# A change to a kernel

A Trainium2 kernel in raw Bass. Each change is traced through the code before it is run; then its result is given, and at the end why.

## The inputs

From the reference program:

~~~python
D_MODEL = 1024
BATCH = 1
SEQ = 256
DEPTH = 2
GRID_W = 64
CTX_LEN = 256
HEAD_DIM = 64
N_SLOTS = D_MODEL // HEAD_DIM
CONV_CH = D_MODEL // 2
CONV_W = 3
NA_HEADS = N_SLOTS // 2
NA_ROWS = 8
NA_COLS = 16
SWA_HEADS = N_SLOTS // 2
SWA_KV_HEADS = max(1, SWA_HEADS // 4)
SWA_WINDOW = 128
BLOCK = 128
DIFF_HEADS = N_SLOTS // 4
D_FF = 256 * math.ceil(8 * D_MODEL / 3 / 256)
N_EXPERTS = 8
TOP_K = 2
D_FF_EXPERT = D_FF // 2
ROPE_THETA = 10000.0
EPS = 1e-6
NEG = -1e30
N_EVEN = (DEPTH + 1) // 2
N_ODD = DEPTH // 2
NA_W = NA_HEADS * HEAD_DIM
EV_Q = 3 * CONV_CH + NA_W
EV_KV = 2 * NA_W
EV_OUT = CONV_CH + NA_W
C_Q = SWA_HEADS * HEAD_DIM
C_KV = SWA_KV_HEADS * HEAD_DIM
D_QK = DIFF_HEADS * 2 * HEAD_DIM
D_V = DIFF_HEADS * 2 * HEAD_DIM
OD_Q = C_Q + D_QK
OD_KV = 2 * C_KV + D_QK + D_V
OD_OUT = C_Q + D_V
NORM_EPS = 1e-6
D_FF_2 = 2816
CONV_CH_2 = 1024
CONV_WIDTH = 31
SSM_D_INNER = 1024
SSM_HEAD_DIM = 64
SSM_HEADS = SSM_D_INNER // SSM_HEAD_DIM
SSM_GROUPS = 2
def setup_inputs(seed=0):
    out = dict(first_inputs(seed))
    for name, value in second_inputs(seed + 1).items():
        if name != "x":
            out[name + "_2"] = value
    return out
def setup_inputs(seed=0):
    import zlib
    import numpy as np
    out = dict(_drawn_inputs(seed))
    spreads = {}
    factors = {'ev_q_g': 8.0,
     'ev_k_g': 8.0,
     'ev_rpb': 8.0,
     'od_cq_g': 8.0,
     'od_ck_g': 8.0,
     'od_sink': 8.0,
     'od_dq_g': 6.592,
     'od_dk_g': 3.808,
     'od_lam_q1': 2.892,
     'od_lam_k2': 4.086,
     'od_subln_g': 3.364,
     'conv_dw_b_2': 2.708,
     'conv_ln_b_2': 5.211,
     'ssm_conv_b_2': 3.173}
    for name, (base, spread) in spreads.items():
        noise = np.random.default_rng([zlib.crc32(name.encode()), seed]).standard_normal(out[name].shape)
        drawn = base * np.exp(spread * noise) if base else spread * noise
        out[name] = jnp.asarray(drawn.astype(out[name].dtype))
    for name, factor in factors.items():
        out[name] = (out[name] * factor).astype(out[name].dtype)
    return out
~~~

## The kernel

This version passes the check below. Parts that the changes do not touch are left out, as marked.

~~~python
from contextlib import ExitStack
import concourse.bass as bass
from concourse import mybir
import numpy as np
F32 = mybir.dt.float32
F32R = mybir.dt.float32r
ACT = mybir.ActivationFunctionType
ALU = mybir.AluOpType
AX = mybir.AxisListType
P = 128
TOK = 256
NT = TOK // P
D = 1024
KD = D // P
N = 512
HD = 64
# ... lines 17 to 21 left out
EXPERTS = 8
# ... lines 23 to 29 left out
        self.turn = None
# ... lines 31 to 35 left out
def twice(count, ahead):
    if count.turn is None:
        return 2 * count.n + ahead
    return count.turn * (2 * count.per) + (2 * count.n + ahead)
# ... lines 40 to 51 left out
        self.eng, self.sem, self.plan, self.key, self.n = eng, sem, plan, key, 0
    def put(self, ins, name=None):
        ins.then_inc(self.sem, 1)
        self.n += 1
        for each in name if isinstance(name, tuple) else (name,):
            if each:
                self.plan["new"][each] = (self.key, self.n)
        return ins
    def link(self, ins, name=None):
        self.put(ins, name)
        self.eng.wait_ge(self.sem, self.n)
# ... lines 63 to 66 left out
    after = (i[:, None] > i[None, :]) * 1.0
# ... lines 68 to 73 left out
    before = np.broadcast_to((e[None, :] < e[:, None]).reshape(1, -1) * 1.0, (P, EXPERTS * EXPERTS))
    iota = np.broadcast_to(np.arange(TOK + 1) * 1.0, (P, TOK + 1))
    base = np.concatenate([ident, upto, after, lat, ctx, before, pick, iota], 1)
# ... lines 77 to 97 left out
def program(nc, a, out, plan):
# ... lines 99 to 102 left out
    def sem(name):
        if name not in sems:
            sems[name] = ctx.enter_context(nc.semaphore(name))
        return sems[name]
# ... lines 107 to 114 left out
    xhi = sb("xhi", [P, KD, TOK], F32R)
    xlo = sb("xlo", [P, KD, TOK], F32R)
    tmp = sb("tmp", [P, NT, D])
# ... lines 118 to 122 left out
    ident, upto, after = kb[:, 0:P], kb[:, P:2 * P], kb[:, 2 * P:3 * P]
    pick_lat, pick_ctx = kb[:, 3 * P:4 * P], kb[:, 4 * P:5 * P]
    before = kb[:, 5 * P:5 * P + 64]
# ... lines 126 to 133 left out
    negm = sb("negm", [P, 64])
    den = sb("den", [P, 64])
    mhalf = sb("mhalf", [P, 96])
    few = sb("few", [P, 16])
    seed, epsc, onec, sublng, lame = few[:, 0:2], few[:, 2:3], few[:, 3:4], few[:, 4:5], few[:, 5:9]
# ... lines 139 to 161 left out
    R_E = region("e", p=([P, 2, NT, 6 * N], F32), qT=([P, 4, 2 * TOK], F32), kT=([P, 4, 2 * TOK], F32),
# ... lines 163 to 175 left out
    R_M = region("m", hhi=([P, FT, TOK], F32R), hlo=([P, FT, TOK], F32R), xmhi=([P, NT, D], F32R),
# ... lines 177 to 181 left out
    QKV = 4608
    R_A = region("a", p=([P, NT, QKV], F32), qT=([P, 12, TOK], F32), kT=([P, 12, TOK], F32),
                 dist=([P, NT, TOK], F32R), dil=([P, 3, NT, TOK], F32R), slope=([P, 8, P], F32R),
                 one=([P, P], F32R))
    psum = [ctx.enter_context(nc.psum_tensor(f"bank{i}", [P, N], F32)) for i in range(8)]
# ... lines 187 to 226 left out
        def after(self, name):
            if not plan["dry"]:
                key, n = old[name]
                self.eng.wait_ge(sem(f"{key}_done"), n)
# ... lines 231 to 233 left out
    class Split:
# ... lines 235 to 243 left out
        def half(self, j):
            if self.r.turn is None and self.r.n >= self.total:
                return
            slot, s = self.r.n % RAWS, (2 * self.r.n + j) % 4
            rows, n = 2, N
            if self.r.turn is None and self.r.n in self.shapes:
                rows, n = self.shapes[self.r.n][j], self.shapes[self.r.n][2]
            part, whole = raw[slot][:, 2 * j:2 * j + rows, 0:n], whi[s][:, 0:rows, 0:n]
            if self.high:
                halved = self.r.turn is None and self.r.n == self.halved
                if halved and j == 0:
                    self.eng.wait_ge(sem("first_half"), 16)
                if j == int(halved):
                    v = 16 * (self.r.n // RAWS + 1)
                    if self.r.turn is not None:
                        v = self.r.turn * (16 * self.r.per // RAWS) + v
                    self.eng.wait_ge(sem(f"raw_in{slot}"), v)
                if 2 * self.r.n + j >= 4:
                    self.eng.wait_ge(sem("w_used"), twice(self.r, j - 3))
                nc.scalar.activation(whole, part, ACT.Copy).then_inc(sem("w_hi"), 1)
            else:
                self.eng.wait_ge(sem("w_hi"), twice(self.r, j + 1))
                nc.vector.tensor_tensor(wlo[s][:, 0:rows, 0:n], part, whole.bitcast(F32), ALU.subtract)\
                    .then_inc(sem("w_lo"), 1)
        def step(self, between=None, urgent=False):
            ahead = self.until is None or self.r.n < self.until
            if ahead and not urgent:
                self.half(0)
            self.used.n += 1
            if between:
                self.eng.wait_ge(sem("w_used"), twice(self.used, 0))
                between()
            if ahead and urgent:
                self.half(0)
            if ahead:
                self.half(1)
                self.r.n += 1
            if self.beside:
                self.beside(self.steps)
                self.steps += 1
# ... lines 284 to 289 stand in the diff
                self.r.n += 1
        def first(self):
            self.until = None
# ... lines 293 to 296 left out
    class Use:
# ... lines 298 to 301 left out
        def between_tiles(self, work):
            self.amid = work
        def tile_by_tile(self, xh, xl, k0, kt, n, banks, start, stop, mark=None):
            cut = 1 if kt == 2 else 2
            for t, bank in enumerate(banks):
# ... lines 307 to 310 left out
                for j, (b0, b1) in enumerate(((0, cut), (cut, kt))):
                    s = (2 * self.r.n + j) % 4
                    if t == 0:
                        self.eng.wait_ge(sem("w_lo"), twice(self.r, j + 1))
# ... lines 315 to 320 left out
                    if t == len(banks) - 1:
                        ins.then_inc(sem("w_used"), 1)
# ... lines 323 to 325 left out
        def unit(self, xh, xl, k0, kt, n, banks, start, stop):
# ... lines 327 to 329 left out
            for j, (b0, b1) in enumerate(((0, cut), (cut, kt))):
                s = (2 * self.r.n + j) % 4
                self.eng.wait_ge(sem("w_lo"), twice(self.r, j + 1))
# ... lines 333 to 351 left out
                ins.then_inc(sem("w_used"), 1)
# ... lines 353 to 368 left out
                            ins.then_inc(sem("w_used"), 1)
# ... lines 370 to 438 left out
        def pair(self, n, former, also=None, later=None):
# ... lines 440 to 487 left out
        def pair(self, n, former, tile, roots=None):
# ... lines 489 to 501 left out
        def down(self, f, post=None):
# ... lines 503 to 542 left out
        def down(self, f, post=None):
# ... lines 544 to 568 left out
    row_root = lambda t: ss[:, 92 + t:93 + t]
    def dense(side, post=None, roots=None):
# ... lines 571 to 593 left out
        def after(self, *names):
            for name in names:
                if plan["dry"]:
                    continue
                key, n = old[name]
                self.eng.wait_ge(sem(f"{key}_done"), n)
    def blocks(cols_, order):
        return [b if isinstance(b, tuple) else (b, min(N, cols_ - b)) for b in (order or range(0, cols_, N))]
# ... lines 602 to 604 left out
    def project_load(ld, w, k, cols_, first=0, extra=None, order=None):
# ... lines 606 to 609 left out
    def project_pe(e, s, xs, cols_, tag, extra=None, order=None, by_tile=False):
        for i, (c, n) in enumerate(blocks(cols_, order)):
            if e.outs.n >= 3:
                e.eng.wait_ge(sem("out_done"), e.outs.n - 2)
            total = sum(k for _, _, k in xs)
            done = 0
            for xh, xl, k in xs:
                for k0 in range(0, k, 4):
                    banks = (G, U, O)[e.outs.n % 3]
                    if by_tile and c + N >= cols_ and done + 4 == total:
                        s.tile_by_tile(xh, xl, k0, 4, n, banks, done == 0, True, "tile_out")
                    else:
                        s.unit(xh, xl, k0, 4, n, banks, done == 0, done + 4 == total)
                    done += 4
            e.outs.n += 1
            if extra:
                extra(i)
    def project_act(e, s, k, cols_, to, extra=None, post=None, order=None, scale=None, roots=None, held=False):
        narrow_units(s, k, cols_, order)
        for i, (c, n) in enumerate(blocks(cols_, order)):
            banks = (G, U, O)[e.outs.n % 3]
            def take():
                if post:
                    post(c // N, banks)
                    e.eng.sem_inc(sem("out_done"), 1)
                    return
                if roots and i == 0:
                    roots()
                for t in range(NT):
                    ins = nc.scalar.activation(to(t, c, n), banks[t][:, 0:n], ACT.Copy,
                                               scale=scale(t) if scale else 1.0)
                ins.then_inc(sem("out_done"), 1)
            for u in range(k // P // 4):
                if post and c + N >= cols_ and u == k // P // 4 - 1:
# ... lines 644 to 661 stand in the diff
            if extra:
                extra(i)
    def tiled(dep, t):
        return dep + str(t) if dep.endswith(":h") else dep
    def rms_act(e, src, tag, *deps):
# ... lines 667 to 695 left out
        banks = norm_banks(e, norm_kind(tag))
# ... lines 697 to 716 left out
    def norm_dve(e, src, tag, to=None, between=None):
# ... lines 718 to 731 left out
        banks = norm_banks(e, norm_kind(tag))
# ... lines 733 to 748 left out
        banks = turn_banks(e, tag, posted)
# ... lines 750 to 756 left out
        for t, half in ahead:
# ... lines 758 to 765 left out
        s.needs[(0, 0)] = lambda: e.after(f"{tag}:x00")
        s.needs[(1, 0)] = second_tile
        s.needs[(0, 4)] = second_half
        s.needs[(1, 4)] = lambda: e.after(f"{tag}:x11")
    def raw_act(e, s, tag, of, gain_, posted):
        banks = turn_banks(e, tag, posted)
# ... lines 772 to 793 left out
        banks = turn_banks(e, tag, posted)
# ... lines 795 to 854 left out
        for n, (row, to) in enumerate(vec_sums(p)):
# ... lines 856 to 890 left out
        f.down(FF, also=lambda c, n: inside_ffn_pe(e, f, (FF1, IN_O0)[st], c, n))
# ... lines 892 to 922 left out
        e.eng.wait_ge(sem("out_done"), outs + c + 1)
# ... lines 924 to 933 left out
        e.eng.wait_ge(sem("out_done"), outs + c + 1)
# ... lines 935 to 943 left out
    def resid_dve(e, hh, tag, outs=None, banks=GATES):
        e.after(tag + ":gate")
        if outs is not None:
            e.eng.wait_ge(sem("out_done"), outs)
# ... lines 948 to 999 left out
    LATE = {(0, 0): ({0: [6], 1: [7], 2: [8], 3: [9]}, 4), (0, 1): ({0: [4], 1: [5], 2: [10], 3: [11]}, None)}
    late_rows = tmp[:, :, :].rearrange("p t d -> p (t d)")
    def late(l, st, chunk_, turn_=None):
        chunks, turn_at = LATE[l, st]
        def extra(i):
            for c in chunks.get(i, ()):
                chunk_(c)
            if turn_ and i == turn_at:
                turn_()
        return extra
# ... lines 1010 to 1020 left out
            e.eng.wait_ge(sem("out_done"), e.outs.n - 2)
# ... lines 1022 to 1040 left out
                e.eng.wait_ge(sem("out_done"), 2)
# ... lines 1042 to 1047 left out
        e.eng.wait_ge(sem("out_done"), 4)
# ... lines 1049 to 1052 left out
            e.eng.wait_ge(sem("out_done"), e.outs.n - 1)
# ... lines 1054 to 1056 left out
    def mod_chunk_act(e, s, c):
        bank = (G, U, O)[e.outs.n % 3][0]
        part, c0 = c // 2, c * N % D
        to = {0: mr[0:4, c0:c0 + N], 1: mr[0:4, D + c0:D + c0 + N], 2: gates[0:4, 0, c0:c0 + N],
              3: late_rows[0:4, c0:c0 + N], 4: late_rows[0:4, D + c0:D + c0 + N],
              5: gates[0:4, 1, c0:c0 + N]}[part]
        def take():
            nc.scalar.activation(to, bank[0:4, :], ACT.Copy).then_inc(sem("out_done"), 1)
        s.step()
        s.step(take)
        e.outs.n += 1
# ... lines 1068 to 1075 left out
    def first_norm_act(e, half):
        banks = norm_banks(e, "first")
        scale, shift = modulated(0, 0, 0)
# ... lines 1079 to 1087 left out
    def mod_columns_dve(e, i, gain, cols_, name, bank=None):
# ... lines 1089 to 1091 left out
        for st in range(2):
            e.link(nc.vector.scalar_tensor_tensor(out=scal[:, i, :, st], in0=mod[:, 2 * i + 1, :, st],
                                                  scalar=1.0, in1=gain, op0=ALU.add, op1=ALU.mult), name)
    def mod_dve(e, s):
        for n, c in enumerate(EARLY):
# ... lines 1097 to 1101 left out
                early_columns_dve(e, 0)
            elif n == 2:
# ... lines 1104 to 1109 stand in the diff
        got = EARLY_COLS[half][:, 0:32].rearrange("p (a k s) -> p a k s", a=2, s=2)
        for i in range(2):
            e.link(nc.vector.tensor_copy(mod[:, i, ks, :], got[:, i, ks, :]))
        for st in range(2):
# ... lines 1114 to 1121 left out
    class Early:
# ... lines 1123 to 1142 left out
        def cut_dve(self, e, s, r):
            e.after(f"{self.tag}:xe{r}")
            e.eng.wait_ge(sem("w_used"), twice(s.used, 0))
# ... lines 1146 to 1158 left out
    def scores_of(it, i):
        bank, n, adds = SC[i % 2], it["n"], it["adds"]
        ins = nc.tensor.matmul(bank[:, 0:n], it["q"], it["k"], start=True, stop=not adds)
        for j, (l_, r_) in enumerate(adds):
            ins = nc.tensor.matmul(bank[:, 0:r_.shape[-1]], l_, r_, start=False, stop=j == len(adds) - 1)
        return ins
# ... lines 1165 to 1169 left out
    def turned_over(it, u, row):
# ... lines 1171 to 1177 stand in the diff
        def scores(i):
            if ready:
                ready(e, i)
            if i >= 2:
                e.eng.wait_ge(sem("exp_done"), base + i - 1)
# ... lines 1183 to 1194 stand in the diff
                e.eng.wait_ge(sem("probT_done"), tb + i - 1)
            if turn:
                turn(e, i)
            turned_over(items[i], i, prob[i % 2]).then_inc(sem("prob_turned"), 1)
            if i >= 1:
                outputs(i - 1)
            if aside:
                aside(e, i)
        outputs(last - 1)
    def attn_dve(e, base, items, every=None, tb=None):
        tb = base if tb is None else tb
        def take(i):
            e.eng.wait_ge(sem("prob_turned"), tb + i + 1)
            if i >= 2:
                e.eng.wait_ge(sem("out_ready"), tb + i - 1)
            n = items[i]["n"]
            nc.vector.tensor_copy(probT[i % 2][:, 0:n], PT[i % 2][:, 0:n]).then_inc(sem("probT_done"), 1)
        for i, it in enumerate(items):
            e.eng.wait_ge(sem("scores"), base + i + 1)
            nc.vector.tensor_reduce(negm[:, i:i + 1], SC[i % 2][:, 0:it["n"]], AX.X, ALU.max, negate=True)\
                .then_inc(sem("max_done"), 1)
            if i >= 1:
                take(i - 1)
# ... lines 1218 to 1226 stand in the diff
            if i >= 2:
                e.eng.wait_ge(sem("prob_turned"), tb + i - 1)
            nc.scalar.activation(prob[i % 2][:, 0:it["n"]], SC[i % 2][:, 0:it["n"]], ACT.Exp,
                                 bias=negm[:, i:i + 1], accum_out=den[:, i:i + 1]).then_inc(sem("exp_done"), 1)
    def odd_first_pe(e, items):
# ... lines 1232 to 1234 left out
        for i in range(2):
            e.after(f"ckT{i}")
            scores_of(items[i], i).then_inc(sem("scores"), 1)
    def odd_attn_pe(e, s, base, items):
        last, place = len(items), odd_places(items)
        def scores(i):
            if i == FIRST_PAIR:
                e.after("dlT", "dkT")
            e.eng.wait_ge(sem("exp_done"), base + i - 1)
            scores_of(items[i], i).then_inc(sem("scores"), 1)
        def outputs(i):
# ... lines 1246 to 1248 left out
            product_of(items[i], place[i]).then_inc(sem("out_ready"), 1)
# ... lines 1250 to 1259 left out
        for i in range(last):
            if i + 2 < last:
                scores(i + 2)
            if i == 0:
                e.eng.wait_ge(sem("out_done"), e.outs.n)
            if i == last - 1:
                break
            if i in place:
                turn_over(i)
                if waiting is not None:
# ... lines 1270 to 1280 left out
            e.eng.wait_ge(sem("scores"), base + i + 1)
# ... lines 1282 to 1295 left out
                e.eng.wait_ge(sem("out_ready"), base + u - 1)
# ... lines 1297 to 1314 left out
    def paired(ap, half):
        return ap.rearrange("p (j s d) -> p j s d", s=2, d=HD)[:, :, half, :]
    def over(col_ap, heads, width):
        return col_ap.rearrange("p (h o) -> p h o", o=1).broadcast_to([P, heads, width])
    p_e, qT, kT, cT = R_E["p"], R_E["qT"], R_E["kT"], R_E["cT"]
# ... lines 1320 to 1326 left out
        items = []
# ... lines 1328 to 1342 left out
    EV_ORDER = [c * N for c in (3, 4, 0, 1, 2, 5)]
# ... lines 1344 to 1350 left out
    def even_pool(e):
# ... lines 1352 to 1356 left out
        for hd in range(NA_H):
            if hd >= 2:
                e.eng.wait_ge(sem("scores"), 2 * (hd - 1))
# ... lines 1360 to 1397 left out
    def even_ctx_dve(e, i, outs):
        if i < NT:
            if i == 0:
                e.eng.wait_ge(sem("out_done"), outs)
            gated_dve(e, 0, i)
        if i == 2:
# ... lines 1404 to 1411 stand in the diff
                e.after("convT0")
            for b in range(2 * (i - 17), 2 * (i - 17) + 2):
                conv_tile_dve(e, 0, b)
    def odd_zeros_dve(e, st):
        e.after(f"qT_ps{st}")
        e.link(nc.vector.memset(p_e[0:HD, st, :, 1536:2048], 0.0), f"odd zeros{st}")
    def even_lat_act(e, i, outs):
# ... lines 1419 to 1424 left out
        if i in (6, 7):
            if i == 6:
                e.eng.wait_ge(sem("out_done"), outs + 3)
            even_squares_act(e, 0, i - 6)
    def even_ctx_act(e, i, outs):
        if i == 4:
            even_q_out(e, 0, T)
        if i == 6:
            e.eng.wait_ge(sem("out_done"), outs + 3)
# ... lines 1434 to 1438 left out
        if i in (12, 16):
# ... lines 1440 to 1447 stand in the diff
                c = (b % 2) * TOK + t * P
                ins = nc.tensor.transpose(banks[b // 2][:, c:c + P], src(t)[:, at + b * P:at + b * P + P], ident)
        return ins
    def even_ctx_pe(e, i):
        rows_ = lambda st: lambda t: p_e[:, st, t, :]
# ... lines 1453 to 1464 left out
        if i == 4:
            e.after("convT0", "qk_e:1")
            e.put(turn_pairs(T, rows_(1), 2048), "kT_ps1")
            e.eng.wait_ge(sem("out_done"), e.outs.n - 1)
# ... lines 1469 to 1496 left out
    def conv_tile_dve(e, st, b, to=None, gate=None):
        to = xf if to is None else to
# ... lines 1499 to 1517 left out
        e.eng.wait_ge(sem("out_ready"), base + n_items)
# ... lines 1519 to 1526 left out
    def heads_out_pe(e, tag, rows_=lambda t: tmp[:, t, :]):
        e.after(tag + ":o")
        for b in range(4):
            for t in range(NT):
                c = (b % 2) * TOK + t * P
                ins = nc.tensor.transpose(psum[6 + b // 2][:, c:c + P], rows_(t)[:, b * P:b * P + P], ident)
        e.put(ins, tag + ":oT_ps")
# ... lines 1534 to 1554 left out
        s.needs[2] = between
# ... lines 1556 to 1571 left out
            ins.then_inc(sem("out_done"), 2)
# ... lines 1573 to 1581 left out
            e.eng.wait_ge(sem("out_done"), e.outs.n)
# ... lines 1583 to 1598 left out
        items = []
# ... lines 1600 to 1611 left out
        items = []
# ... lines 1613 to 1637 left out
        e.link(nc.vector.scalar_tensor_tensor(out=c, in0=c, scalar=lame[:, 0:1], in1=den[:, n - 1:n],
                                              op0=ALU.mult, op1=ALU.mult))
        own, other = rows4[(i - 1) % 4], rows4[i % 4]
        e.put(nc.vector.scalar_tensor_tensor(out=other, in0=other, scalar=c, in1=own,
                                             op0=ALU.mult, op1=ALU.add), f"merged{i}")
# ... lines 1643 to 1727 left out
            e.eng.wait_ge(sem("out_done"), outs + 2)
# ... lines 1729 to 1738 left out
            e.eng.wait_ge(sem("out_done"), outs + 2)
# ... lines 1740 to 1751 left out
            e.eng.wait_ge(sem("out_done"), outs)
# ... lines 1753 to 1763 left out
            e.eng.wait_ge(sem("out_done"), outs + 2)
# ... lines 1765 to 1828 left out
        e.eng.wait_ge(sem("out_done"), e.outs.n)
# ... lines 1830 to 1884 left out
        e.eng.wait_ge(sem("out_ready"), base + odd_places(items)[W_LAST[half]] + 1)
# ... lines 1886 to 1903 left out
            e.eng.wait_ge(sem("w_used"), twice(s.used, 0))
            odd_values_act(e, e.outs.n - 1, 1).then_inc(sem("out_done"), 1)
# ... lines 1906 to 1944 left out
        e.eng.wait_ge(sem("out_ready"), base + odd_places(items)[(D_HALF, len(items) - 1)[half]] + 1)
# ... lines 1946 to 1983 left out
    mhi, mlo, xmhi, xmlo, ohi, olo, sel, selT, mask, kept, turn, order, slot_of, weight, share, ids = R_M.values()
# ... lines 1985 to 1996 left out
        s.until = s.used.n + ahead
# ... lines 1998 to 2072 left out
        e.link(nc.vector.scalar_tensor_tensor(out=kept[:, 0, :], in0=O[0][:, 64:72], scalar=float(EXPERTS),
                                              in1=kept[:, 1, :], op0=ALU.mult, op1=ALU.add))
# ... lines 2075 to 2131 left out
        banks = G
# ... lines 2133 to 2143 left out
        for banks, rows in ((G, xmhi), (T, xmlo)):
# ... lines 2145 to 2154 left out
        for banks, x_ in ((G, xhi), (T, xlo)):
# ... lines 2156 to 2362 left out
        def post(c, banks, done=None):
# ... lines 2364 to 2378 left out
        def post(c, banks, done=None):
# ... lines 2380 to 2398 left out
        e.link(nc.vector.scalar_tensor_tensor(out=h[:, t, part], in0=y[:, t, part], scalar=ss[:, t:t + 1],
                                              in1=h[:, t, part], op0=ALU.mult, op1=ALU.add),
               (f"{tag}:h{t}{half}", tag + ":h"))
# ... lines 2402 to 2430 left out
    HY_ORDER = [c * N for c in (2, 3, 0, 1, 6, 7, 8, 4, 5)]
# ... lines 2432 to 2864 left out
    def dil_cut_dve(e, t):
        part = lambda ap: ap[:, 0:4, t * P:t * P + P]
        e.after(f"att_a:oT{t}")
        e.link(nc.vector.tensor_copy(part(xhi), part(xf)))
        e.put(nc.vector.tensor_tensor(part(xlo), part(xf), part(xhi).bitcast(F32), ALU.subtract), f"cat_a:x{t}")
    def dil_aside_pe(e, i):
        if i == A_TURN:
            dil_turn_pe(e, 0, PT[(i - 1) % 2])
# ... lines 2873 to 2879 stand in the diff
            dil_turn_act(e, 0, PT[(A_TURN - 1) % 2])
    def dil_out_pe(e, s):
        def ready(t):
            if t:
                dil_turn_pe(e, 1, psum[6])
            e.after(f"cat_a:x{t}")
        s.tiles_apart(xhi, xlo, N, [(G, U, O)[(e.outs.n + c) % 3] for c in range(2)], ready)
        e.outs.n += 2
    p_a, qTa, kTa, dist, dil, slope, one = (R_A[n] for n in ("p", "qT", "kT", "dist", "dil", "slope", "one"))
# ... lines 2889 to 2906 left out
    def raw_out(gi):
        return (y if gi < 4 else hc)[:, (gi % 4) // 2, (gi % 2) * N:(gi % 2) * N + N]
# ... lines 2909 to 2918 left out
    def dil_act(e, i):
# ... lines 2920 to 2925 left out
        if i == 5:
            for hd in range(8):
                e.put(nc.scalar.activation(slope[:, hd, :], ident, ACT.Copy, scale=2.0 ** -(hd + 1)), "masks")
        if i % 2 == 0 and 4 <= i < 4 + 2 * 6:
            r = i // 2 - 2
# ... lines 2931 to 2936 stand in the diff
                    e.put(nc.scalar.activation(flat3(kTa[:, at:at + 2, :]), T[b][:, :], ACT.Copy), f"dilqk{r}")
                    continue
                e.put(nc.scalar.activation(flat3(qTa[0:HD, at:at + 2, :]), T[b][0:HD, :], ACT.Copy, scale=HD ** -0.5))
                e.put(nc.scalar.activation(odd_rows[r][HD:P, 2 * b * TOK:2 * b * TOK + 2 * TOK], T[b][HD:P, :], ACT.Copy,
                                           scale=HD ** -0.5), f"dilqk{r}")
    def dil_pe(e, i):
        if 1 <= i <= 6:
            r = i - 1
            e.eng.wait_ge(sem("out_done"), e.outs.n - 1)
            if r:
                e.after(f"dilqk{r - 1}")
            for b in range(4):
                for t in range(NT):
# ... lines 2950 to 2957 stand in the diff
                if i == at:
                    part(e, base, 0)
            if i in (31, 32, 34):
                merge_scale_dve(e, 0, (31, 32, 34).index(i))
            if i in (35, 36):
                merge_add_dve(e, 0, i - 34, raw_out(0))
            if i == A_TURN + 4:
                dil_cut_dve(e, 0)
        def raw_take(gi):
            e.eng.wait_ge(sem("out_ready"), TURNED4 + 8 * gi + 8)
            for half in range(2):
                e.link(nc.vector.tensor_copy(paired(raw_out(gi), half),
                                             paired(psum[4 + 2 * (gi % 2) + half][:, :], half)), f"raw{gi}")
        return every, raw_take
    grp = lambda ap, t, g: ap[:, (t * 3 + g) * 8:(t * 3 + g) * 8 + 8]
# ... lines 2973 to 2990 left out
    def merge_scale_dve(e, t, g):
        part = raw_out(t * 3 + g)
        e.link(nc.vector.tensor_tensor(heads(part), heads(part), over(grp(negm, t, g), 8, HD), ALU.mult))
    def merge_add_dve(e, t, g, to):
        former = raw_out(t * 3) if g == 1 else to
        e.link(nc.vector.tensor_tensor(to, former, raw_out(t * 3 + g), ALU.add), f"att_a:o{t}")
# ... lines 2997 to 3006 stand in the diff
               f"weight exps{t}")
    p_ctx = [p_e[:, 1, t, 0:2 * D] for t in range(NT)]
    halves_of = lambda ap: lambda t: ap[:, t * D:t * D + D]
    dead = p_e[:, 0, :, :].rearrange("p t c -> p (t c)")
# ... lines 3011 to 3015 left out
    def context_conv_pe(e, s):
# ... lines 3017 to 3024 left out
        def extra(i):
# ... lines 3026 to 3044 left out
    def ff0_pe(e, s):
# ... lines 3046 to 3051 left out
        def extra(i):
# ... lines 3053 to 3085 left out
    def inside_ffn_pe(e, f, x, c, n):
        if c == 0 and n in (2, 4):
            if n == 2:
# ... lines 3089 to 3094 stand in the diff
    TURNED4 = 56
    STAGES = plan["stop"]
    def on(n):
        return STAGES >= n
    with ctx:
        block = ctx.enter_context(nc.Block())
        @block.sync
        def _(sp):
            ld = Load(sp)
            mod_load(ld, 0, EARLY)
            for st in range(2):
                project_load(ld, a["ev_w_in"][0], D, 6 * N, extra=late(0, st, lambda c: mod_load(ld, 0, (c,))),
                             order=EV_ORDER)
# ... lines 3108 to 3189 left out
        def _(act):
# ... lines 3191 to 3194 left out
            for name in ("silu_done", "turned_hi"):
                act.sem_inc(sem(name), 1)
            s.first()
# ... lines 3198 to 3220 stand in the diff
                    dense_mod_act(e, f, st)
                s.with_(None)
            if on(3):
                act.sem_inc(sem("out_done"), 2)
# ... lines 3225 to 3241 left out
            if on(5):
                roots = lambda tag: lambda: e.after(f"{tag}:root0", f"{tag}:root1")
# ... lines 3244 to 3248 left out
                project_act(e, s, D, HYB - SSM_H, lambda t, c, n: p_h[:, t, c:c + n], scale=row_root,
                            roots=roots("in_h"), order=HY_ORDER)
# ... lines 3251 to 3255 left out
            if on(6):
                for tag, l, g_, of, posted in (("a1", 0, 4, "rh", "proj"), ("b0", 1, 0, "ra1", "ffn")):
                    raw_act(e, s, tag, of, lambda k: gain_b2(l, g_)[:, k:k + 1], posted)
# ... lines 3259 to 3267 stand in the diff
                raw_act(e, s, "b1", "rat", lambda k: gain_b2(1, 4)[:, k:k + 1], "proj")
                dense(f, post_act(e, s, "rb1"), roots("b1"))
        @block.vector
        def _(dve):
# ... lines 3272 to 3275 left out
            for name in ("product_ready", "turned_lo", "y_done"):
                dve.sem_inc(sem(name), 1)
            s.first()
            mod_dve(e, s)
            for st in range(2):
                if st == 0:
# ... lines 3282 to 3300 stand in the diff
                    if i in (8, 10):
# ... lines 3302 to 3304 left out
                            context_gated_dve(e, (i - 8) // 2)
# ... lines 3306 to 3311 stand in the diff
                project_dve(e, s, D, D)
                s.with_(None)
# ... lines 3314 to 3319 stand in the diff
                    dense_mod_dve(e, f, st)
# ... lines 3321 to 3338 left out
            if on(5):
                roots = lambda tag: lambda: e.after(f"{tag}:root0", f"{tag}:root1")
# ... lines 3341 to 3351 left out
            if on(6):
                for i, (tag, l, g_, of, posted) in enumerate((("a1", 0, 4, "rh", "proj"), ("b0", 1, 0, "ra1", "ffn"))):
# ... lines 3354 to 3363 stand in the diff
                project_dve(e, s, D // 2, D, post=lambda c, banks, done=None: rat(c, banks, done) if done
                            else e.link(rat(c, banks)))
                raw_dve(e, s, "b1", "rat", lambda k: gain_b2(1, 4)[:, k:k + 1], "proj")
                dense(f, post_dve(e, "rb1", 5), roots("b1"))
                resid2_dve(e, "rb1", 1, 1)
        @block.tensor
        def _(pe):
            e = Engine(pe, "pe")
            s = Use(pe)
            f = FfnPe(pe, s)
# ... lines 3374 to 3379 stand in the diff
                    s.needs[2] = lambda: last_early_pe(e)
                chunks = late_pe(e, s, 0, st)
                def also(i):
                    if st == 0 and i == 4:
                        e.after("in_e1:xe1")
# ... lines 3385 to 3405 stand in the diff
                    follow(e, s, f"ff{st}")
                    dense_mod_pe(e, f, st)
                    resid_pe(e, f"res_f{st}", (pick_lat, pick_ctx)[st], 1)
            if on(3):
                e.outs.n += 2
                e.after("in_o0:xe1")
                for st, n in enumerate((OW, OW - OQ)):
                    follow(e, s, f"in_o{st}")
                    def also(i):
                        if st:
                            odd_q_pe(e, i)
                            if i == 1:
                                s.needs[6] = lambda: s.between_tiles(lambda: odd_first_pe(e, O_ITEMS))
                        elif i == 0:
                            pe.wait_ge(sem("y_done"), f.ys.n)
                        elif i in (2, 3):
                            IN_O1.turn_pe(e, i - 2)
# ... lines 3423 to 3438 left out
            if on(6):
                for tag, of, posted in (("a1", "rh", "proj"), ("b0", "ra1", "ffn")):
# ... lines 3441 to 3452 stand in the diff
def kernel(**inputs):
# ... lines 3454 to 3477 left out
~~~

## The check

Each version is built for the chip and then run in the instruction-level simulator with its race detector on. The run must end, and the outputs must be finite and agree with the reference within bounds. A version can fail by a data race, a semaphore race, a deadlock, NaN or inf, wrong values, a read of memory that it has not written, or a refusal by the build. The simulator fills memory that was never written with NaN and refuses most reads of bytes that still belong to an earlier tile. The race detector takes semaphore waits and drains, with what follows from them, as order. Queue order serves between TensorE's matmuls and transposes, except in the row-tile case below; on another engine it does not order a compute instruction's write after an earlier compute instruction's read, whatever the distance. It also counts as data races, when nothing orders them, two engines on one PSUM bank and 32-partition quadrant, reads included; two matmuls from different row tiles of one tiling mode into one bank and quadrant; and two Pool instructions in which different Q7 cores both read or both write the same 16 partitions, the cores being counted from each operand's start partition. A wait on an engine's compute instruction covers its earlier compute instructions. Most reads of SBUF or PSUM bytes last written under another tensor's name are refused, padding included.

## Change 1, to the kernel above

~~~diff
--- before.py
+++ after.py
@@ -284,6 +284,9 @@
         def last(self, work):
             self.used.n += 1
             work(lambda: self.eng.wait_ge(sem("w_used"), twice(self.used, 0)))
+        def open_step(self):
+            self.half(0)
+            self.used.n += 1
         def late(self, j):
             self.half(j)
             if j == 1:
@@ -644,18 +647,25 @@
                     s.last(lambda done: post(1, banks, done))
                     e.eng.sem_inc(sem("out_done"), 1)
                     continue
-                mine = u == k // P // 4 - 1 and not (held and i == len(blocks(cols_, order)) - 1)
-                s.step(take if mine else None)
+                final = held and u == k // P // 4 - 1 and i == len(blocks(cols_, order)) - 1
+                if final and s.until is None:
+                    s.open_step()
+                    continue
+                s.step(take if u == k // P // 4 - 1 and not final else None)
             e.outs.n += 1
             if extra:
                 extra(i)
-    def project_dve(e, s, k, cols_, extra=None, post=None, order=None):
+        return lambda t: nc.scalar.activation(to(t, c, n), banks[t][:, 0:n], ACT.Copy, scale=scale(t) if scale else 1.0)
+    def project_dve(e, s, k, cols_, extra=None, post=None, order=None, opened=False):
         narrow_units(s, k, cols_, order)
         for i, (c, n) in enumerate(blocks(cols_, order)):
             banks = (G, U, O)[e.outs.n % 3]
             for u in range(k // P // 4):
                 if post and c + N >= cols_ and u == k // P // 4 - 1:
                     s.last(lambda done: post(1, banks, done))
+                    continue
+                if opened and u == k // P // 4 - 1 and i == len(blocks(cols_, order)) - 1:
+                    s.open_step()
                     continue
                 s.step((lambda: post(c // N, banks)) if post and u == k // P // 4 - 1 else None)
             e.outs.n += 1
@@ -1104,6 +1114,8 @@
                 cut_x(e, "in_e0", range(2), lambda b: f"in_e0:xf{2 * b + 1}")
         early_columns_dve(e, 1)
         cut_x(e, "in_e0", range(2, 4), lambda b: f"in_e0:xf{2 * b + 1}")
+    def exp_table_act(e):
+        e.put(nc.scalar.activation(few[:, 15:16], onec, ACT.Exp))
     def early_columns_dve(e, half):
         e.after(f"mod0:cols{half}")
         ks = slice(4 * half, 4 * half + 4)
@@ -1171,7 +1183,13 @@
         for k in range(it["n"] // P):
             ins = nc.tensor.transpose(PT[u % 2][:, k * P:k * P + P], row[:, k * P:k * P + P], ident)
         return ins
-    def attn_pe(e, base, items, ready, *deps, turn=None, aside=None, tb=None):
+    def attn_first_pe(e, items, ready, *deps):
+        e.after(*deps)
+        for i in range(2):
+            if ready:
+                ready(e, i)
+            scores_of(items[i], i).then_inc(sem("scores"), 1)
+    def attn_pe(e, base, items, ready, *deps, turn=None, aside=None, tb=None, begun=False):
         e.after(*deps)
         last = len(items)
         tb = base if tb is None else tb
@@ -1183,12 +1201,15 @@
             scores_of(items[i], i).then_inc(sem("scores"), 1)
         def outputs(i):
             e.eng.wait_ge(sem("probT_done"), tb + i + 1)
+            if begun and i == 0:
+                e.eng.wait_ge(sem("out_done"), e.outs.n)
             if items[i].get("o_free"):
                 items[i]["o_free"](e)
             product_of(items[i], i).then_inc(sem("out_ready"), 1)
-        scores(0)
+        if not begun:
+            scores(0)
         for i in range(last):
-            if i + 1 < last:
+            if i + 1 < last and not (begun and i == 0):
                 scores(i + 1)
             e.eng.wait_ge(sem("exp_done"), base + i + 1)
             if i >= 2:
@@ -1218,9 +1239,15 @@
             if every:
                 every(i)
         take(len(items) - 1)
-    def attn_act(e, base, items, also=None, tb=None):
+    def attn_act(e, base, items, also=None, tb=None, values=None, used=None):
         tb = base if tb is None else tb
         for i, it in enumerate(items):
+            if values and i == 0:
+                e.eng.wait_ge(sem("scores"), base + 1)
+                e.put(values(0))
+            if values and i == 2:
+                e.eng.wait_ge(sem("w_used"), twice(used, 0))
+                values(1).then_inc(sem("out_done"), 1)
             if also:
                 also(i)
             e.eng.wait_ge(sem("max_done"), base + i + 1)
@@ -1404,8 +1431,8 @@
             e.put(nc.vector.memset(cT[:, :, 0:1], 0.0))
             e.link(nc.vector.memset(cT[:, :, TOK + 1:TOK + 2], 0.0), "pads")
             e.link(nc.vector.memset(qT[HD:P, :, :], 0.0), "even zeros")
-        if i == 5:
-            odd_zeros_dve(e, 0)
+        if i in (5, 16):
+            odd_zeros_dve(e, i // 16)
         even_heads_dve(e, 1, i)
         if i in (17, 18):
             if i == 17:
@@ -1440,8 +1467,8 @@
             (conv_u_act, conv_g_act)[i // 16](e, 0, T)
         if i == 18:
             even_k_out(e, 1)
-        if i == 19:
             even_q_out(e, 1, (G, U, O)[(outs + 10) % 3])
+            exp_table_act(e)
     def turn_pairs(banks, src, at):
         for b in range(4):
             for t in range(NT):
@@ -2873,7 +2900,10 @@
     def dil_before_turn_pe(e, i):
         if i == A_TURN + 1:
             e.after("att_a:oT0")
-    def dil_also_act(e, i):
+    DIL_HI, DIL_LO = 4, 5
+    def dil_also_act(e, s, i):
+        if i == DIL_HI:
+            s.late(1)
         if i == 30:
             merge_act(e, 0)
         if i == A_TURN + 2:
@@ -2931,6 +2961,8 @@
             e.after(f"dilT{r}")
             if r == 0:
                 e.after("qa zeros")
+            if r == 5:
+                exp_table_act(e)
             for b in range(2):
                 at = 4 * (r % 3) + 2 * b
                 if r >= 3:
@@ -2950,8 +2982,10 @@
                     c, at = (b % 2) * TOK + t * P, r * N + b * P
                     ins = nc.tensor.transpose(T[b // 2][:, c:c + P], p_a[:, t, at:at + P], ident)
             e.put(ins, f"dilT{r}")
-    def dil_every(e, base):
+    def dil_every(e, s, base):
         def every(i):
+            if i == DIL_LO:
+                s.late(1)
             if i >= 9 and (i - 9) % 8 == 0:
                 raw_take((i - 9) // 8)
             for at, part in ((27, merge_low_dve), (30, merge_share_dve)):
@@ -2997,10 +3031,15 @@
     def merge_dve(e, base):
         merge_low_dve(e, base, 1)
         merge_share_dve(e, base, 1)
-        for g in range(3):
+        for g in range(2):
             merge_scale_dve(e, 1, g)
-            if g:
-                merge_add_dve(e, 1, g, tmp[:, 1, 0:N])
+        merge_add_dve(e, 1, 1, tmp[:, 1, 0:N])
+        e.eng.wait_ge(sem("out_ready"), TURNED4 + len(A_ITEMS))
+        share = grp(negm, 1, 2).rearrange("p (j s) -> p j s", s=2)
+        for half in range(2):
+            e.link(nc.vector.tensor_tensor(paired(raw_out(5), half), paired(psum[6 + half][:, :], half),
+                                           share[:, :, half:half + 1].broadcast_to([P, 4, HD]), ALU.mult))
+        merge_add_dve(e, 1, 2, tmp[:, 1, 0:N])
     def merge_act(e, t):
         e.after(f"merge low{t}")
         e.link(nc.scalar.activation(negm[:, 24 * t:24 * t + 24], negm[:, 24 * t:24 * t + 24], ACT.Exp),
@@ -3089,6 +3128,7 @@
                 e.eng.wait_ge(sem("silu_done"), f.pairs.at(0))
             x.turn_pe(e, n // 4)
     E_ITEMS = [even_items(0), free_gates(even_items(1))]
+    EV_STEPS = 2 * (len(EV_ORDER) + sum(len(c) for c in LATE[0, 1][0].values()))
     LATE_HI, LATE_LO = (1, 2, 3, 5), (5, 7, 9, 11)
     O_ITEMS, A_ITEMS = odd_items(), dilated_items()
     ATT0 = [0, 16, 32, 48, 64]
@@ -3198,23 +3238,30 @@
             mod_act(e, s)
             for st in range(2):
                 s.with_(lambda i, outs=e.outs.n: (even_lat_act, even_ctx_act)[st](e, i, outs))
-                project_act(e, s, D, 6 * N, lambda t, c, n: p_e[:, st, t, c:c + n],
-                            late(0, st, lambda c: mod_chunk_act(e, s, c)), order=EV_ORDER)
+                s.until = s.used.n + EV_STEPS if st else None
+                values = project_act(e, s, D, 6 * N, lambda t, c, n: p_e[:, st, t, c:c + n],
+                                     late(0, st, lambda c: mod_chunk_act(e, s, c)), order=EV_ORDER, held=st == 1)
             s.with_(None)
             for st in range(2):
                 def squares(i):
-                    if st and i in LATE_HI:
+                    if i in LATE_HI:
                         s.late(LATE_HI.index(i) % 2)
                     if st and i in (4, 6):
                         e.after("res_e0:h")
                         FF0.squares_act(e, (i - 4) // 2)
-                attn_act(e, ATT0[st], E_ITEMS[st], squares)
+                attn_act(e, ATT0[st], E_ITEMS[st], squares, values=None if st else values, used=s.used)
                 s.until = None
                 heads_out_act(e, f"att_e{st}")
+                if st:
+                    act.sem_inc(sem("out_done"), 1)
+                    e.outs.n += 1
                 s.with_(lambda i, outs=e.outs.n: (context_conv_act, ff0_act)[st](e, i, outs))
                 s.until = None if st else s.r.n + 2
                 project_act(e, s, D, D, lambda t, c, n: y[:, t, c:c + n])
                 s.with_(None)
+                if st:
+                    act.sem_inc(sem("out_done"), 2)
+                    e.outs.n += 2
             if on(2):
                 for st in range(2):
                     s.with_(lambda i: inside_ffn_act(e, (FF1, IN_O0)[st], ("res_e1:h", "res_f0:h")[st], i))
@@ -3259,9 +3306,10 @@
                     dense(f, post_act(e, s, "r" + tag), roots(tag))
                 raw_act(e, s, "in_at", "rb0", lambda k: gain_b2(1, 2)[:, k:k + 1], "ffn")
                 s.with_(lambda i: dil_act(e, i))
-                project_act(e, s, D, QKV, lambda t, c, n: p_a[:, t, c:c + n], scale=row_root, roots=roots("in_at"))
+                values = project_act(e, s, D, QKV, lambda t, c, n: p_a[:, t, c:c + n], scale=row_root,
+                                     roots=roots("in_at"), held=True)
                 s.with_(None)
-                attn_act(e, ATT0[4], A_ITEMS, lambda i: dil_also_act(e, i), tb=TURNED4)
+                attn_act(e, ATT0[4], A_ITEMS, lambda i: dil_also_act(e, s, i), tb=TURNED4, values=values, used=s.used)
                 merge_act(e, 1)
                 dil_turn_act(e, 1, psum[6])
                 project_act(e, s, D // 2, D, None, post=post_act(e, s, "rat"))
@@ -3282,19 +3330,18 @@
                     s.with_(lambda i: even_lat_dve(e, s, i))
                 else:
                     s.with_(lambda i, outs=e.outs.n: even_ctx_dve(e, i, outs))
+                s.until = s.used.n + EV_STEPS if st else None
                 project_dve(e, s, D, 6 * N, late(0, st, lambda c: mod_chunk_dve(e, s)), order=EV_ORDER)
                 if st == 0:
                     mod_columns_dve(e, 1, gain2(0), "late0:cols", "late0")
-            e.eng.wait_ge(sem("out_done"), e.outs.n)
             s.with_(None)
-            odd_zeros_dve(e, 1)
             for st, src in enumerate((h, hc)):
                 def every(i):
                     if st and i == 0:
                         resid_scale_dve(e, "res_e0", first_out, 1)
                     if st and i in (1, 2):
                         resid_add_dve(e, h, "res_e0", i - 1)
-                    if st and i in LATE_LO:
+                    if i in LATE_LO:
                         s.late(LATE_LO.index(i) % 2)
                     if i in (4, 6):
                         cut_pair(e, f"cat_e{st}", (i - 4) // 2, conv1_out if st else None)
@@ -3306,6 +3353,7 @@
                 attn_dve(e, ATT0[st], E_ITEMS[st], every=every)
                 heads_out_dve(e, f"att_e{st}", 16, ATT0[st], lambda half: slice(half, 7 + half, 2))
                 cut_x(e, f"cat_e{st}", range(2, 4), lambda b: f"att_e{st}:oT{b}")
+                e.outs.n += st
                 first_out = e.outs.n
                 s.until = None if st else s.r.n + 2
                 s.with_(lambda i: ff0_dve(e, s, i, first_out) if st else context_conv_dve(e, i, first_out))
@@ -3314,6 +3362,7 @@
                 if st:
                     resid_half_dve(e, src, f"res_e{st}", first_out, 0)
                     resid_half_dve(e, src, f"res_e{st}", first_out, 1)
+                    e.outs.n += 2
             if on(2):
                 for st, src in enumerate((h, hc)):
                     s.with_(lambda i: inside_ffn_dve(e, s, (FF1, IN_O0)[st], i))
@@ -3354,10 +3403,9 @@
                     raw_dve(e, s, tag, of, lambda k: gain_b2(l, g_)[:, k:k + 1], posted)
                     dense(f, post_dve(e, "r" + tag, 2 + i), roots(tag))
                 raw_dve(e, s, "in_at", "rb0", lambda k: gain_b2(1, 2)[:, k:k + 1], "ffn")
-                project_dve(e, s, D, QKV)
-                every, raw_take = dil_every(e, ATT0[4])
+                project_dve(e, s, D, QKV, opened=True)
+                every, raw_take = dil_every(e, s, ATT0[4])
                 attn_dve(e, ATT0[4], A_ITEMS, every=every, tb=TURNED4)
-                raw_take(5)
                 merge_dve(e, ATT0[4])
                 dil_cut_dve(e, 1)
                 rat = post_dve(e, "rat", 4)
@@ -3374,6 +3422,9 @@
             pe.sem_inc(sem("turned"), 1)
             setup_pe(e)
             mod_pe(e, s)
+            def even_ready(e, i):
+                if i % NT == 0:
+                    e.after(f"bias{i // NT}")
             for st in range(2):
                 follow(e, s, f"in_e{st}")
                 if st == 0:
@@ -3385,21 +3436,25 @@
                     chunks(i)
                     if st:
                         even_ctx_pe(e, i)
+                        if i == 4:
+                            s.needs[6] = lambda: s.between_tiles(lambda: attn_first_pe(
+                                e, E_ITEMS[0], even_ready, "qT0", "kT0", "kT1", "qT1", "odd zeros0"))
                     elif i in (1, 2):
                         IN_E1.turn_pe(e, i - 1)
                 project_pe(e, s, [(xhi, xlo, KD)], 6 * N, f"in_e{st}", also, EV_ORDER)
-            e.eng.wait_ge(sem("out_done"), e.outs.n)
             for st in range(2):
-                def ready(e, i):
-                    if st == 0 and i % NT == 0:
-                        e.after(f"bias{i // NT}")
-                e.eng.wait_ge(sem("out_done"), e.outs.n)
-                attn_pe(e, ATT0[st], E_ITEMS[st], ready, f"qT{st}", "kT0", "kT1", "qT1", f"convT{st}", f"convU{st}",
-                        f"odd zeros{st}")
-                heads_out_pe(e, f"att_e{st}")
+                e.eng.wait_ge(sem("out_done"), e.outs.n - (0 if st else 1))
+                attn_pe(e, ATT0[st], E_ITEMS[st], None if st else even_ready, f"qT{st}", "kT0", "kT1", "qT1",
+                        f"convT{st}", f"convU{st}", f"odd zeros{st}", begun=st == 0)
                 follow(e, s, f"cat_e{st}")
+                def heads_out():
+                    e.after(f"cat_e{st}:x1")
+                    heads_out_pe(e, f"att_e{st}")
+                s.needs[2] = heads_out
+                e.outs.n += st
                 extra = (context_conv_pe, ff0_pe)[st](e, s)
                 project_pe(e, s, [(xhi, xlo, KD)], D, f"out_e{st}", extra)
+                e.outs.n += 2 * st
             if on(2):
                 e.eng.wait_ge(sem("out_done"), e.outs.n)
                 for st in range(2):
@@ -3441,12 +3496,17 @@
                     raw_pe(e, s, tag, of, posted)
                     dense(f)
                 raw_pe(e, s, "in_at", "rb0", "ffn")
-                project_pe(e, s, [(xhi, xlo, KD)], QKV, "in_at", lambda i: dil_pe(e, i))
-                e.eng.wait_ge(sem("out_done"), e.outs.n)
+                def also(i):
+                    dil_pe(e, i)
+                    if i == QKV // N - 2:
+                        s.needs[6] = lambda: s.between_tiles(lambda: attn_first_pe(
+                            e, A_ITEMS, None, "dilqk2", "dilqk5", "masks", "qa last zeros"))
+                project_pe(e, s, [(xhi, xlo, KD)], QKV, "in_at", also)
+                e.eng.wait_ge(sem("out_done"), e.outs.n - 1)
                 attn_pe(e, ATT0[4], A_ITEMS, lambda e, i: e.after(f"raw{i // 8 - 2}") if i % 8 == 0 and i >= 16
                         else None, "dilqk2", "dilqk5", "masks", "qa last zeros",
                         turn=lambda e, i: dil_before_turn_pe(e, i), aside=lambda e, i: dil_aside_pe(e, i),
-                        tb=TURNED4)
+                        tb=TURNED4, begun=True)
                 dil_out_pe(e, s)
                 raw_pe(e, s, "b1", "rat", "proj")
                 dense(f)
~~~

### Trace

1. Hunks in diff order.
- `Split.open_step`: one half split, `used.n` plus one.
- `project_act` with `held` leaves the last take out and returns `lambda t: nc.scalar.activation(to(t, c, n), ...)`; `project_dve` gains `opened`.
- `exp_table_act` writes `few[:, 15:16]` from `onec`.
- `attn_first_pe` issues scores 0 and 1 early; `attn_pe` gains `begun`, with an `out_done` wait in `outputs(0)`.
- `attn_act` gains `values`: tile 0 at i=0, tile 1 at i=2 with the `out_done` increment.
- `odd_zeros_dve(e, 1)` moves to i=16; `even_q_out(e, 1)` moves to i=18.
- Dilated: late half at ACT i=4 and DVE i=5; `merge_dve` reads `psum[6 + half]` directly.
- Blocks: `EV_STEPS` bounds `until`; late halves in both even attentions; `outs.n` is shifted by 1 and 2; `heads_out_pe` moves into `needs[2]`; two `out_done` waits are removed.

2. Does `EV_STEPS` match the steps run? `EV_ORDER` has 6 blocks and `LATE[0, 1]` lists chunks 4, 5, 10, 11, so 2*(6+4) = 20. Blocks 0 to 3 with their chunks take steps 0 to 15, block 4 takes 16 and 17, block 5 takes 18 and 19. With a lead of two units, the bound stops splitting for the last two steps. Late halves at ACT i=1,2,3,5 then split two units, and DVE follows at 5,7,9,11. Next, `s.until = s.r.n + 2` lets the four steps of the out projection split two more. The counts agree on both engines.

3. Can the early scores deadlock with the held take? `needs[6]` is set after block 4 of 0..5, ahead of the last block. It covers the last half unit, whose first half has already incremented `w_used`. ACT at i=0 waits `scores` base+1, which PE issues after tile 0, so `values(0)` reads a finished bank. At i=2 ACT waits `w_used` at `twice(used, 0)`, after which tile 1 is complete. PE `outputs(0)` runs in trip 1 and waits `out_done` at `e.outs.n`, which `values(1)` supplies without needing any product. No cycle appears in the printed lines.

4. Is `qT1` available to `attn_first_pe`? `even_q_out(e, 1, ...)` now runs at ACT step 18, before the held step 19. Its bank index `outs + 10` fits a turn issued after block 4: PE then has `outs + 9`, and its wait for `e.outs.n - 1` frees the third-last bank. The PE turn line itself is left out. `odd_zeros1` at DVE step 16 waits `qT_ps1`; the helper that gives `qk_e:1` is not shown, so its step cannot be checked.

5. Do the shifted output counts agree? ACT adds 1 with `sem_inc(..., 1)` after the second even attention, PE `+= st`, DVE `+= st`. After the second out projection ACT adds 2 with `sem_inc(..., 2)`, PE `2 * st`, DVE 2. The total of 3 restores the three-bank rotation.

6. Dilated path: `open_step` at last unit L splits half 0 of unit L+2, needing `w_used` 2L+1, which the first half of unit L gives. ACT i=4 finishes half 1, needing 2L+2. DVE i=5 waits `w_hi` from that. `beside` is skipped at index 17, where the printed `dil_act` branches do nothing. QKV is nine blocks, so `i == 7` is the right trip. `merge_dve` waits `TURNED4 + len(A_ITEMS)` before reading `psum[6]` and `psum[7]`, each a single PSUM operand beside an SBUF share.

7. Where do the held values land? The ACT caller passes `lambda t, c, n: p_e[:, st, t, c:c + n]` inside `for st in range(2)`. The returned function calls `to(t, c, n)` only when `values(t)` is called. `c`, `n` and `banks` belong to the finished `project_act` call and keep block 5: c = 2560, n = 512, the V columns. `st`, however, is the variable of the engine function, not a default argument. Is it still 1 at the call?

8. The call is in the second loop, `for st in range(2)`, at `attn_act(..., values=None if st else values, used=s.used)`. That passes `values` only when `st` is 0, and this loop has rebound the same variable. So `values(0)` and `values(1)` write `p_e[:, 0, 0, 2560:3072]` and `p_e[:, 0, 1, 2560:3072]`, not `p_e[:, 1, t, 2560:3072]`. The neighbouring lambdas bind `outs=e.outs.n` as a default but leave `st` free; those run within their own trip, whereas this one does not. The dilated lambda has no loop variable and is sound.

9. What does this destroy? The latent stream's V, written by ACT in the st=0 projection, is overwritten with the context's V. The context's V columns lose their only printed writer: block 5 of st=1 is the held block, and its `step` receives `None`. `project_act` writes no other V for st=1. The zeros at `p_e[0:HD, 1, :, 1536:2048]` do not reach column 2560.

10. Is this a race instead? Both V writes are on ACT with many waits between, and PE product 0 waits `out_done` at `e.outs.n`, which `values(1)` raises. The wrong address is therefore ordered, and synchronisation reports nothing there. The even item builder is left out, but the `kT1` wait before latent attention shows that the context keys take part; the matching V is the block at `p_e[:, 1, t, 2560:3072]`. The first product that takes a context value reads bytes no instruction has written under `p`. Even if only the second attention read them, that read comes later with no printed writer.

11. Remaining: `exp_table_act` writes one column and reads `onec`; the printed views of `few` end at column 8. `heads_out_pe` inside `needs[2]` waits `cat_e{st}:x1`, which the DVE `cut_pair` in attention supplies. Neither displaces the finding.

12. Forecast: the late-bound `st` is certain on every schedule. It leaves the context V of the first layer unwritten, and the product matmuls then read it. The read of never-written memory comes before any comparison; NaN in the outputs is the same fault seen later, and plain wrong values rank last.

Verdict before the run: it reads memory that it has not written, or goes out of bounds (chance of passing: 4 in 100).

### Result

The version read memory that it had not written, or went out of bounds.

~~~text
RuntimeError: Attempt to read data for sbuf tensor e_p (id: 62) accessed memory that's uninitialized
~~~

## Trying a fix

Steps 7 to 9 found it: the uninitialized tensor `e_p` (id: 62) is `p_e`, whose `p_e[:, 1, t, 2560:3072]` lost its writer because the returned lambda reads a rebound `st`. Binding `st` when the lambda is made restores the address. The dilated lambda has no such variable.

~~~diff
--- before.py
+++ after.py
@@ -3240,5 +3240,5 @@
                 s.with_(lambda i, outs=e.outs.n: (even_lat_act, even_ctx_act)[st](e, i, outs))
                 s.until = s.used.n + EV_STEPS if st else None
-                values = project_act(e, s, D, 6 * N, lambda t, c, n: p_e[:, st, t, c:c + n],
+                values = project_act(e, s, D, 6 * N, lambda t, c, n, st=st: p_e[:, st, t, c:c + n],
                                      late(0, st, lambda c: mod_chunk_act(e, s, c)), order=EV_ORDER, held=st == 1)
             s.with_(None)
~~~

With `st` fixed at 1, `values(0)` and `values(1)` fill the context V and leave the latent V alone, before `outputs(0)` passes its `out_done` wait. No count or space changes. The remaining risk is a second fault hidden by the early stop: the extra `sem_inc` of 2 on `out_done`, the late halves or the `heads_out` wait, some of which rest on left-out lines. The counts traced agree, so passing is likelier than not. Chance of passing: 76 in 100.

The patched version passed the check.

The pass confirms the cause and shows that the `sem_inc` of 2, the late halves and the `heads_out` wait, doubted partly on left-out lines, trip nothing in the simulator; the patched version was not run on a chip. The patch cures the fault: `values` now writes the context columns. It adds no wait and gives up no part of the change. The dilated lambda needs no such binding.

## Why change 1 failed

The rule is Python's and shows in the code: a lambda reads a free variable when it is called, while a default argument is fixed when the lambda is made. In the passing kernel before the change the same lambda was called inside `project_act`, within its own trip, so `st` was right.

A chip would be harmed too: the code overwrites the latent values and never stores the context's, whatever a checker sees (not run).

The trace in hindsight. The forecast was right. Steps 7 to 9 decided it. The columns recount: the last entry of `EV_ORDER` is 5 * N, so c = 2560 and n = 512.

Step 4 is false in "frees the third-last bank": after block 4 the last output has index `outs + 8`, so the wait for `e.outs.n - 1`, which is `outs + 8`, frees the second-last, `outs + 7`, and that is the bank of `outs + 10`; the fit that the step claims stands. Step 6's index 17 holds: QKV gives nine blocks of two steps, 0 to 17, and `open_step` does not call `beside`.

The item builder is left out, so step 10 inferred the reader. Steps 4 and 6 rested partly on unseen lines. The patched version's pass settles their doubts for the simulator.

To carry over. When a change makes a function return a closure that is called after the caller's loop has ended or rebound its variable, check every free variable of the callbacks inside it for the value it holds at the call.
